# A change to a kernel

A Trainium2 kernel in raw Bass. Each change is traced through the code before it is run; then its result is given, and at the end why.

## The inputs

From the reference program:

~~~python
D_MODEL = 1024
BATCH = 1
SEQ = 256
DEPTH = 1
A_HEADS = 8
A_HEAD_DIM = 64
A_WIDTH = A_HEADS * A_HEAD_DIM
DILATED_PATTERNS = ((128, 1), (512, 4), (2048, 16))
BAND_BLOCK = 128
B_HEADS = 4
QK_NOPE_DIM = 128
QK_ROPE_DIM = 64
QK_HEAD_DIM = QK_NOPE_DIM + QK_ROPE_DIM
V_HEAD_DIM = 128
Q_LORA_RANK = 256
KV_LORA_RANK = 256
B_WIDTH = B_HEADS * V_HEAD_DIM
ROPE_THETA = 10000.0
Q_BLOCK = 128
MIX_WIDTH = A_WIDTH + B_WIDTH
IN_PROJ_WIDTH = 3 * A_WIDTH + Q_LORA_RANK + KV_LORA_RANK + QK_ROPE_DIM
NUM_BUCKETS = 32
MAX_DISTANCE = 2048
N_EXPERTS = 32
TOP_K = 4
D_FF = D_MODEL
SWIGLU_LIMIT = 7.0
SWIGLU_ALPHA = 1.702
EXPERT_BLOCK = 256
RMS_EPS = 1e-6
kernel_name = 'hybrid_dilated_mla_moe_block'
_drawn_inputs = setup_inputs
def setup_inputs(seed: int = 0) -> dict:
    key = jax.random.key(seed)
    ks = jax.random.split(key, 20)
    f32 = jnp.float32
    def nrm(k, shape, scale):
        return jax.random.normal(k, shape, f32) * scale
    def gain(k, shape):
        return 1.0 + 0.02 * jax.random.normal(k, shape, f32)
    L = DEPTH
    return {
        'x': nrm(ks[0], (BATCH, SEQ, D_MODEL), 1.0),
        'attn_norm_g': gain(ks[1], (L, D_MODEL)),
        'w_in': nrm(ks[2], (L, D_MODEL, IN_PROJ_WIDTH), D_MODEL ** -0.5),
        'a_q_norm_g': gain(ks[3], (L, A_HEAD_DIM)),
        'a_k_norm_g': gain(ks[4], (L, A_HEAD_DIM)),
        'rel_bias': nrm(ks[5], (NUM_BUCKETS, A_HEADS), 0.5),
        'q_a_norm_g': gain(ks[6], (L, Q_LORA_RANK)),
        'w_q_b': nrm(ks[7], (L, Q_LORA_RANK, B_HEADS * QK_HEAD_DIM), Q_LORA_RANK ** -0.5),
        'kv_a_norm_g': gain(ks[8], (L, KV_LORA_RANK)),
        'w_kv_b': nrm(ks[9], (L, KV_LORA_RANK, B_HEADS * (QK_NOPE_DIM + V_HEAD_DIM)), KV_LORA_RANK ** -0.5),
        'b_q_norm_g': gain(ks[10], (L, QK_HEAD_DIM)),
        'b_k_norm_g': gain(ks[11], (L, QK_HEAD_DIM)),
        'w_out': nrm(ks[12], (L, MIX_WIDTH, D_MODEL), MIX_WIDTH ** -0.5),
        'ffn_norm_g': gain(ks[13], (L, D_MODEL)),
        'router_w': nrm(ks[14], (L, D_MODEL, N_EXPERTS), D_MODEL ** -0.5),
        'router_b': nrm(ks[15], (L, N_EXPERTS), 0.01),
        'w_gate_up': nrm(ks[16], (L, N_EXPERTS, D_MODEL, 2 * D_FF), D_MODEL ** -0.5),
        'b_gate_up': nrm(ks[17], (L, N_EXPERTS, 2 * D_FF), 0.02),
        'w_down': nrm(ks[18], (L, N_EXPERTS, D_FF, D_MODEL), D_FF ** -0.5),
        'b_down': nrm(ks[19], (L, N_EXPERTS, D_MODEL), 0.02),
    }
def setup_inputs(seed=0):
    import zlib
    import numpy as np
    out = dict(_drawn_inputs(seed))
    spreads = {}
    factors = {'attn_norm_g': 3.108,
     'a_q_norm_g': 2.935,
     'a_k_norm_g': 6.662,
     'q_a_norm_g': 4.427,
     'b_q_norm_g': 3.984,
     'b_k_norm_g': 4.424,
     'b_gate_up': 5.194,
     'b_down': 21.341,
     'kv_a_norm_g': 3.209,
     'ffn_norm_g': 2.863,
     'router_b': 10.185}
    for name, (base, spread) in spreads.items():
        noise = np.random.default_rng([zlib.crc32(name.encode()), seed]).standard_normal(out[name].shape)
        drawn = base * np.exp(spread * noise) if base else spread * noise
        out[name] = jnp.asarray(drawn.astype(out[name].dtype))
    for name, factor in factors.items():
        out[name] = (out[name] * factor).astype(out[name].dtype)
    return out
~~~

## The kernel

This version passes the check below. Parts that the changes do not touch are left out, as marked.

~~~python
from contextlib import ExitStack
import numpy as np
import concourse.bass as bass
from concourse import mybir
F32 = mybir.dt.float32
BF16 = mybir.dt.bfloat16
I32 = mybir.dt.int32
ALU = mybir.AluOpType
ACT = mybir.ActivationFunctionType
AX = mybir.AxisListType.X
P = 128
SEQ, D = 256, 1024
TT = SEQ // P
KD = D // P
HALF = 512
# ... lines 16 to 22 left out
EXPERTS, TOP_K, FF = 32, 4, 1024
LIMIT, ALPHA = 7.0, 1.702
EPS = 1e-6
BUCKETS, MAX_DIST = 32, 2048
NEG = -1e30
LOW = -3e38
SLOT = 64
# ... lines 30 to 33 left out
NCHUNK, DCHUNK = 4, 2
def constants():
    eye = np.eye(P, dtype=np.float32)
    iota = np.tile(np.arange(1, 65, dtype=np.float32), (P, 1))
    before = np.triu(np.ones((P, P), np.float32), 1)
# ... lines 39 to 42 left out
    ang = np.arange(SEQ, dtype=np.float32)[:, None] * inv[None, :]
    cos, sin = np.cos(ang).astype(np.float32), np.sin(ang).astype(np.float32)
    cc = np.concatenate([cos, cos], 1).reshape(TT, P, ROPE).transpose(1, 0, 2).reshape(P, TT * ROPE)
    ss = np.concatenate([-sin, sin], 1).reshape(TT, P, ROPE).transpose(1, 0, 2).reshape(P, TT * ROPE)
# ... lines 47 to 49 left out
    c_all = np.concatenate([eye, iota, eye3, causal, cc, ss, np.zeros((P, 128), np.float32), before, ones, row, slot_expert], 1)
    d = 255 - np.arange(384)
    df = np.maximum(d, 1).astype(np.float32)
    half = BUCKETS // 2
    log_b = half + (np.log(df / half) / np.float32(np.log(MAX_DIST / half)) * half).astype(np.int32)
    bucket = np.where(d < half, np.maximum(d, 0), np.minimum(log_b, BUCKETS - 1))
# ... lines 56 to 58 left out
    c_rel = np.concatenate([onehot, np.tile(lnc, (BUCKETS, 1))], 1)
    return np.ascontiguousarray(c_all, np.float32), np.ascontiguousarray(c_rel, np.float32)
C_SMALL = P + 64 + EXPERTS
C_ALL_W = C_SMALL + 2 * P + TT * ROPE * 2 + 128 + 2 * P + 1 + EXPERTS
class Steps:
    def __init__(self, sem, names):
        self.sem, self.names, self.next = sem, list(names), 0
        assert len(set(self.names)) == len(self.names)
    def at(self, name):
        return self.names.index(name) + 1
    def done(self, name, instruction):
# ... lines 70 to 75 stand in the diff
    with ExitStack() as ctx:
        def sb(name, shape, dt=F32):
            return ctx.enter_context(nc.sbuf_tensor(name, shape, dt))
        def sem(name):
            return ctx.enter_context(nc.semaphore(name))
        ring = sb("ring", [P, 2 * KD * 2 * FF])
# ... lines 82 to 87 stand in the diff
        work = sb("work", [P, 4352])
        ident = sb("ident", [P, P])[:, :]
        iota = sb("iota", [P, 64])[:, :]
        eye3 = sb("eye3", [P, EXPERTS])[:, :]
        b_gu = sb("b_gu", [P, HALF])[:, :]
# ... lines 93 to 97 left out
        onehot = sb("onehot", [P, 2, SLOT])
# ... lines 99 to 108 left out
        GT, y_flat, xe_flat, sel_flat, selG_flat, hT, gu_flat = (wcut(n) for n in (256, 1024, 1024, 256, 256, 512, 1024))
        assert w0 == 4352
        y_sb = y_flat.rearrange("p (h n) -> p h n", h=2)
        xeT = xe_flat.rearrange("p (k j) -> p k j", k=KD)
        sel = sel_flat.rearrange("p (t j) -> p t j", t=TT)
        selG = selG_flat.rearrange("p (t j) -> p t j", t=TT)
        g_sb, u_sb = gu_flat[:, 0:512], gu_flat[:, 512:1024]
        sqw = work[:, 0:1280]
        zeros = y_flat[:, 0:HALF]
# ... lines 118 to 121 left out
        hT_last = xe_flat[:, 0:512]
        w_router = hT[:, 0:256].rearrange("p (k e) -> p k e", k=KD)
        k_rot = hT[:, 256:384].rearrange("p (t r) -> p t r", t=TT)
        gq_rope, gk_rope = hT[:, 384:448], hT[:, 448:512]
# ... lines 126 to 128 left out
        before, ones = gu_flat[:, 640:768], gu_flat[:, 768:896]
# ... lines 130 to 132 left out
        def chunks_of(g, chunks=NCHUNK, groups=GROUPS):
# ... lines 134 to 170 left out
        mixT = [late[:, 6144 + t * D:6144 + (t + 1) * D].rearrange("p (k t) -> p k t", k=KD) for t in range(TT)]
        h2T = [flat.rearrange("p (k t) -> p k t", k=KD) for flat in (xe_flat, y_flat)]
# ... lines 173 to 203 left out
        rel_pos = [rcut(TT) for _ in range(2)]
        slot_gate = [rcut(TT) for _ in range(2)]
# ... lines 206 to 213 left out
        tdist = R[0:EXPERTS, 400:400 + MORE]
        tlow = R[0:EXPERTS, 440:440 + MORE]
        table = R[:, 480:480 + 3 * MORE]
        pairs = R[:, 560:561]
# ... lines 218 to 223 stand in the diff
        jobs += [(n, "act", n) for n in ("pC0", "pE0", "pK0")]
        jobs += [(f"xT1{g}", "dve", f"xT1{g}") for g in range(2)] + [(n, "act", n) for n in ("pC1", "pE1", "pK1")]
        jobs += [("gB", "dve", "gB"), ("cT0", "dve", "cT0")]
# ... lines 227 to 238 left out
        place_of = {(t, h): (n, j) for n, (t, hs) in heads_of.items() for j, h in enumerate(hs)}
        jobs += [(n, "dve", f"s{t}h{hs[-1]}") for n, (t, hs) in heads_of.items()]
# ... lines 241 to 247 left out
        ps_gate, ps_up, ps_a, ps_b = (bank[(len(jobs) + n) % 8] for n in range(4, 8))
        jobs += [(n, "dve", n if n[:4] != "rank" else f"posr{n[4]}") for n in tail]
        tail_done = ("oP00", "oP10", "hT00", "oP01", "hT10", "hT01", "oP11a", "lg0", "oP11b", "rank0", "oP11", "hT11", "lg1", "rank1")
        job_at = {n: i for i, (n, _, _) in enumerate(jobs)}
        def bank_of(name):
            return bank[bank_at[job_at[name]]]
        gate_of, up_of, down_of = (ps_gate, ps_a), (ps_up, ps_b), (ps_up, ps_a)
        y_acc = [[bank_of(f"oP{t}{h}") for h in range(2)] for t in range(TT)]
        pe_steps, dve_steps, act_steps, pool_steps = sem("pe_steps"), sem("dve_steps"), sem("act_steps"), sem("pool_steps")
        def first_home(k):
            ps, k0 = (ps_gate, 0) if k < 2 else (ps_a, 2) if k < 6 else (ps_b, 6)
            return ps, (k - k0) * PAIR
        PE = Steps(pe_steps, list(first_done) + [n for n, _, _ in jobs[:-len(tail)] if n not in first_done] + list(tail_done) + ["cnt", "cum", "gateT", "table"])
# ... lines 261 to 289 left out
        POOL = Steps(pool_steps,
                     ["half", "px0", "px1"]
# ... lines 292 to 294 left out
        ld = {n: sem("ld_" + n) for n in ("x0", "x0b", "x1", "g_attn", "gains", "ident", "const", "wCK0", "wCK1", "wCK2", "wCK3", "wCK4", "wCK6", "wQ", "wV", "lora", "rel", "small", "wout0", "wout1",
                                          "bias_a", "b_gu", "b_dn", "gain_pk")}
        st_rev, st_bias = sem("st_rev"), sem("st_bias")
# ... lines 298 to 304 stand in the diff
        xet_first_done, xet_first_ready = sem("xet_first_done"), sem("xet_first_ready")
        gu_first, gu_half = sem("gu_first"), sem("gu_half")
        gt_done, gt_ready = sem("gt_done"), sem("gt_ready")
        gate_ready, up_ready, upgate_ready = sem("gate_ready"), sem("up_ready"), sem("upgate_ready")
# ... lines 309 to 316 stand in the diff
            return t[:, c * (KD // NCHUNK):(c + n) * (KD // NCHUNK), :]
        def gu_dram(e, c, n=1):
# ... lines 319 to 326 stand in the diff
            return DN[b][:, c * (KD // DCHUNK):(c + 1) * (KD // DCHUNK), :]
        SLABS = ((0, 1), (1, 1), (2, 1), (3, 1), (4, 2), (6, 2))
        block = ctx.enter_context(nc.Block())
        @block.sync
        def _(sp):
            w_rows = w_in[0].rearrange("(k p) n -> p k n", p=P)
            w_out_rows = w_out[0].rearrange("(k p) n -> p k n", p=P)
            sp.dma_start(xs[:, 0, 0:HALF], x[0, 0:P, 0:HALF]).then_inc(ld["x0"], 16)
            sp.dma_start(xs[:, 0, HALF:D], x[0, 0:P, HALF:D]).then_inc(ld["x0b"], 16)
            for k, n in SLABS:
                sp.dma_start(w_ce[:, k:k + n], w_rows[:, k:k + n, C_COL:IN_W]).then_inc(ld[f"wCK{k}"], 16)
                sp.dma_start(w_k[:, k:k + n], w_rows[:, k:k + n, 512:1024]).then_inc(ld[f"wCK{k}"], 16)
                if k == 4:
                    sp.dma_start(xs[:, 1, :], x[0, P:SEQ, :]).then_inc(ld["x1"], 16)
            sp.dma_start(iota, c_all[:, P:P + 64]).then_inc(ld["const"], 16)
            sp.dma_start(eye3, c_all[:, P + 64:C_SMALL]).then_inc(ld["const"], 16)
            sp.dma_start(gu_flat[:, 0:C_ALL_W - C_SMALL], c_all[:, C_SMALL:]).then_inc(ld["const"], 16)
# ... lines 344 to 347 left out
            for j in range(4):
                sp.dma_start(b_raw[j * EXPERTS:(j + 1) * EXPERTS, :], b_gate_up[0][:, j * HALF:(j + 1) * HALF]).then_inc(ld["b_gu"], 16)
            sp.dma_start(w_out_sb[0], w_out_rows[:, :, 0:HALF]).then_inc(ld["wout0"], 16)
            sp.dma_start(w_out_sb[1], w_out_rows[:, :, HALF:D]).then_inc(ld["wout1"], 16)
            for g, done in ((3, "pE1"), (0, "pK1"), (1, "pQ1")):
                sp.wait_ge(pe_steps, PE.at(done))
                for c in chunks_of(g):
                    sp.dma_start(fill(GU[0], c), gu_dram(0, c)).then_inc(gu_loaded[0][c], 16)
            for g in range(GROUPS):
                if g == 0:
                    sp.wait_ge(dve_steps, DVE.at("max12"))
                if g == 2:
                    sp.wait_ge(pe_steps, PE.at("pV1"))
                    for c in chunks_of(2):
                        sp.dma_start(fill(GU[0], c), gu_dram(0, c)).then_inc(gu_loaded[0][c], 16)
                    sp.wait_ge(pe_steps, PE.at("vB1"))
                for c in chunks_of(g):
                    sp.dma_start(fill(GU[1], c), gu_dram(1, c)).then_inc(gu_loaded[1][c], 16)
            def first_down(b, c, k0, n):
                sp.dma_start(dn_fill(b, c)[:, k0:k0 + n, :], dn_dram(b, c)[:, k0:k0 + n, :]).then_inc(dn_loaded[b], 16)
# ... lines 368 to 386 left out
            def expert(slot):
                if isinstance(slot, int):
                    return slot
                return sp.value_load(slot_e[0:1, bass.ds(slot, 1)], min_val=0, max_val=EXPERTS - 1)
            def fetch_first():
                e = [expert(b + 2) for b in range(2)]
                for c in range(NCHUNK):
                    sp.wait_ge(gu_first, c + 1)
                    sp.dma_start(fill(GU[0], c)[:, 0:1, :], gu_dram(e[0], c)[:, 0:1, :]).then_inc(gu_half, 16)
                    sp.wait_ge(gu_used, c + 1)
                    sp.dma_start(fill(GU[0], c)[:, 1:2, :], gu_dram(e[0], c)[:, 1:2, :]).then_inc(gu_loaded[0][c - c % 2], 16)
                for c in range(NCHUNK):
                    sp.wait_ge(gu_used, NCHUNK + c + 1)
                    sp.dma_start(fill(GU[1], c), gu_dram(e[1], c)).then_inc(gu_loaded[1][c - c % 2], 16)
                for n in range(2 * DCHUNK):
                    b, c = n // DCHUNK, n % DCHUNK
                    sp.wait_ge(dn_used, n + 1)
                    sp.dma_start(dn_fill(b, c), dn_dram(e[b], c)).then_inc(dn_loaded[b], 16)
            def fetch(i, fine):
                e = [expert(i * 2 + (b + 2)) for b in range(2)]
                m = 1 if fine else 2
                for b in range(2):
                    for c in range(0, NCHUNK, m):
                        sp.wait_ge(gu_used, i * (2 * NCHUNK) + (b * NCHUNK + c + m))
                        sp.dma_start(fill(GU[b], c, m), gu_dram(e[b], c, m)).then_inc(gu_loaded[b][c - c % 2], 16)
                for b in range(2):
                    if fine:
                        for c in range(DCHUNK):
                            sp.wait_ge(dn_used, i * (2 * DCHUNK) + (b * DCHUNK + c + 1))
                            sp.dma_start(dn_fill(b, c), dn_dram(e[b], c)).then_inc(dn_loaded[b], 16)
                    else:
                        sp.wait_ge(dn_used, i * (2 * DCHUNK) + (b + 1) * DCHUNK)
# ... lines 419 to 433 stand in the diff
            sp.wait_ge(dve_steps, DVE.at("main_e"))
            with sp.Fori(1, FINE) as i:
                fetch(i, True)
# ... lines 437 to 448 stand in the diff
                n = job_at[name]
                last_here = [m for m in range(n) if bank_at[m] == bank_at[n]][-1:]
                for m in last_here:
                    _, engine, step = jobs[m]
# ... lines 453 to 460 left out
            keep_busy(HALF)
            keep_busy(3 * P)
            pe.wait_ge(ld["ident"], 16)
            pe.wait_ge(ld["g_attn"], 16)
            b = begin("gA")
            PE.done("gA", nc.tensor.transpose(b[:, 0:8], gr_a, ident[0:8, 0:8]))
            def turn_in(t):
                pe.wait_ge(ld[f"x{t}"], 16)
                for g in range(2):
# ... lines 470 to 472 left out
                    for j in range(4):
                        last = nc.tensor.transpose(b[:, j * P:(j + 1) * P], xs[:, t, (4 * g + j) * P:(4 * g + j + 1) * P], ident)
# ... lines 475 to 480 left out
            def latent(t):
                pe.wait_ge(dve_steps, DVE.at(f"cT{t}"))
                for name, k0, w, n0, n in (("qba", 0, wqb, 0, 384), ("qbb", 0, wqb, 384, 384), ("kva", 2, wkvb, 0, 512), ("kvb", 2, wkvb, 512, 512)):
                    b = begin(f"{name}{t}")
                    for k in range(2):
                        last = nc.tensor.matmul(b[:, 0:n], cT[:, k0 + k, t * P:(t + 1) * P], w[:, k, n0:n0 + n], start=k == 0, stop=k == 1)
                    PE.done(f"{name}{t}", last)
            def slab(t, k0, n, banks):
                pe.wait_ge(ld[f"wCK{k0}"], 32)
                for k in range(k0, k0 + n):
                    if k % 4 == 0:
                        pe.wait_ge(dve_steps, DVE.at(f"xT{t}{k // 4}"))
                    for name, w in ((f"pC{t}", w_ce[:, k, 0:CE_HALF]), (f"pE{t}", w_ce[:, k, CE_HALF:CE_W]), (f"pK{t}", w_k[:, k, :])):
                        last = nc.tensor.matmul(banks[name][:, 0:w.shape[-1]], xT[:, k, t * P:(t + 1) * P], w, start=k == 0, stop=k == KD - 1)
# ... lines 495 to 575 left out
            for g in range(3):
                pe.wait_ge(pool_steps, POOL.at(f"n0{g}"))
# ... lines 578 to 589 left out
            for g in range(6):
                if g < 2:
                    pe.wait_ge(pool_steps, POOL.at(f"n1{g}"))
                else:
                    pe.wait_ge(dve_steps, DVE.at(f"n1{g}"))
                turn(f"P1{g}", [prob[1][:, 2 * g + j // 2, (j % 2) * P:(j % 2 + 1) * P] for j in range(4)])
            def turned(h, kt):
# ... lines 597 to 630 left out
            def logits(t, ks, b):
                for k in ks:
                    if k % 4 == 0:
                        pe.wait_ge(dve_steps, DVE.at(f"hT{t}{k // 4}"))
# ... lines 635 to 662 left out
            def gather_first(blocks, t):
                for k in blocks:
                    ps, at = first_home(k)
                    last = nc.tensor.matmul(ps[:, at:at + PAIR], hn[:, t, k * P:(k + 1) * P], sel[:, t, :], start=False, stop=t == TT - 1,
                                            skip_group_check=True)
# ... lines 668 to 679 left out
            nc.tensor.matmul(ps_gate[:, 2 * PAIR:4 * PAIR], ident, hn[:, 0, 0:SEQ], start=False, stop=True, skip_group_check=True)
# ... lines 681 to 684 left out
            def scatter():
                for t in range(TT):
                    for h in range(2):
                        nc.tensor.matmul(y_acc[t][h][:, :], GT[:, t * P:(t + 1) * P], y_sb[:, h, :],
                                         start=False, stop=False, skip_group_check=True)
            def add_bias(b):
                for u, ps in enumerate((gate_of[b], up_of[b])):
                    for h in range(2):
                        rows = slice((2 * u + h) * EXPERTS, (2 * u + h + 1) * EXPERTS)
                        nc.tensor.matmul(ps[64 * h:64 * h + 64, :], onehot[rows, b, :], b_gu[rows, :], start=False, stop=False,
                                         tile_position=(rows.start, 64 * h))
            def half_columns(w, h):
                return w.rearrange("p (q h c) -> p q h c", h=2, c=4)[:, :, h, :]
            def gate_up_rows(b, rows):
                for k in rows:
                    for u, ps in enumerate((gate_of[b], up_of[b])):
                        for h in range(2):
                            last = nc.tensor.matmul(ps[64 * h:64 * h + 64, :], xeT[:, k, b * SLOT:(b + 1) * SLOT],
                                                    half_columns(GU[b][:, k, u * FF:(u + 1) * FF], h),
                                                    start=k == 0, stop=k == KD - 1)
                return last
            def gate_up_piece(b, c):
                gate_up_rows(b, range(c * KD // NCHUNK, (c + 1) * KD // NCHUNK)).then_inc(gu_used, 1)
            def gate_up(i, b, pieces, fine=False):
                for c in pieces:
                    if c % 2 == 0:
                        pe.wait_ge(gu_loaded[b][c], i * 32 + 16 if fine else (i + 4) * 16)
                    pe.wait_ge(xet_ready, i * 2 + (1 if c < NCHUNK // 2 else 2))
                    gate_up_piece(b, c)
            def gate_up_first(b, pieces):
                for c in pieces:
                    pe.wait_ge(gu_loaded[b][c], 16)
                    pe.wait_ge(xet_ready, 1 if c < NCHUNK // 2 else 2)
                    if b == 0:
                        gate_up_rows(0, range(2 * c, 2 * c + 1)).then_inc(gu_first, 1)
                        gate_up_rows(0, range(2 * c + 1, 2 * c + 2)).then_inc(gu_used, 1)
                    else:
# ... lines 722 to 728 stand in the diff
                pe.wait_ge(h_ready, n + 1)
                for c in range(4):
                    last = nc.tensor.transpose(ps_gate[:, c * P:(c + 1) * P], g_sb[:, c * P:(c + 1) * P], ident)
                last.then_inc(t_done, 1)
            def place_rows(i):
                pe.wait_ge(sel_ready, i * 2 + 1)
                pe.wait_ge(up_ready, i * 2 + 2)
                for t in range(TT):
                    last = nc.tensor.transpose(ps_b[:, t * P:(t + 1) * P], selG[:, t, :], ident)
                last.then_inc(gt_done, 1)
            def down(b):
                for c in range(DCHUNK):
# ... lines 741 to 747 stand in the diff
                pe.wait_ge(hT_ready, i * 2 + 1)
                pe.wait_ge(dn_loaded[0], dn_count)
                down(0)
                turn_hidden(i * 2 + 1)
                pe.wait_ge(gt_ready, i + 1)
                pe.wait_ge(sel_ready, i * 2 + 2)
                gather(range(0, 4)).then_inc(xet_done, 1)
                gather(range(4, KD)).then_inc(xet_done, 1)
                pe.wait_ge(hT_ready, i * 2 + 2)
# ... lines 757 to 759 left out
                down(1)
            def first_pair():
# ... lines 762 to 766 left out
                gate_up_rows(0, range(1, 2)).then_inc(gu_used, 1)
# ... lines 768 to 777 left out
                for t in range(TT):
                    last = nc.tensor.transpose(gate_ps[:, t * P:(t + 1) * P], gate[:, t, :], ident)
# ... lines 780 to 788 left out
                turn_hidden(0)
# ... lines 790 to 792 left out
                place_rows(0)
                down_both(0, 64)
            def pair_of_experts(i, fine):
                gate_up(i, 0, range(0, 2), fine)
                pe.wait_ge(onehot_ready, i * 2 + 1)
                add_bias(0)
                gate_up(i, 0, range(2, 4), fine)
                pe.wait_ge(y_ready, i * 2 + 1)
                gate_up(i, 1, range(0, 2), fine)
                pe.wait_ge(onehot_ready, i * 2 + 2)
                add_bias(1)
                turn_hidden(i * 2)
                gate_up(i, 1, range(2, 4), fine)
                scatter()
                place_rows(i)
                down_both(i, i * 32 + 64 if fine else (i + 7) * 16)
            cnt_ps, cum_ps, table_ps = ps_b[0:EXPERTS, 0:1], ps_b[0:EXPERTS, 8:9], ps_b[:, 64:64 + 3 * MORE]
            gate_ps = ps_a[0:EXPERTS, 0:SEQ]
            pe.wait_ge(act_steps, ACTS.at("b_gu"))
            def last_pair(i):
                gate_up_last(i, 0, range(0, 2))
                pe.wait_ge(onehot_ready, i * 2 + 1)
                add_bias(0)
# ... lines 816 to 846 stand in the diff
            turns_less = pe.value_load(turns[0:1, 0:1], min_val=EXPERTS // 2 - 1, max_val=(EXPERTS + MAX_MORE) // 2 - 1)
            with pe.Fori(1, FINE + 1) as i:
                pair_of_experts(i, True)
# ... lines 850 to 864 stand in the diff
                act.wait_ge(act_steps, ACTS.at(name))
            act.dma_start(ident, c_all[:, 0:P]).then_inc(ld["ident"], 16)
            act.dma_start(gr_a, attn_norm_g[0].rearrange("(k p) -> k p", p=P)).then_inc(ld["g_attn"], 16)
            def square_x(t):
# ... lines 869 to 871 left out
                ACTS.done(f"sqx{t}", nc.scalar.activation(sq[:, 0:D], xs[:, t, :], ACT.Square, scale=float(D) ** -0.5, accum_out=r_x[:, t:t + 1]))
                own(f"sqx{t}")
            square_x(0)
            act.dma_start(rel_tab, c_rel[:, :]).then_inc(ld["rel"], 16)
# ... lines 876 to 889 left out
            def scaled(name, o, n, r):
                act.wait_ge(pe_steps, PE.at(name))
                ACTS.done(name, nc.scalar.activation(o, bank_of(name)[:, 0:n], ACT.Copy, scale=r))
# ... lines 893 to 911 left out
            act.dma_start(bias_a, bass.AP(dram_bias, P - 1, [[A_HEADS * 384 - 1, P], [384, A_HEADS], [1, SEQ]])).then_inc(ld["bias_a"], 16)
# ... lines 913 to 934 left out
            def copied(name, o, i):
# ... lines 936 to 940 left out
            for t in range(TT):
                cols = slice(t * P, (t + 1) * P)
# ... lines 943 to 962 left out
            for u in range(2):
                for h in range(2):
                    for part in range(2):
                        rows = slice((2 * u + h) * EXPERTS, (2 * u + h + 1) * EXPERTS)
# ... lines 967 to 971 left out
            def square(t, g):
                act.wait_ge(dve_steps, DVE.at(f"oP{t}{g}"))
                half = slice(g * HALF, (g + 1) * HALF)
                ACTS.done(f"sq2_{t}{g}", nc.scalar.activation(hn[:, t, half], xs[:, t, half], ACT.Square, scale=float(D) ** -0.5,
                                                              accum_out=ss_2[:, t, g:g + 1]))
            def normalise(t):
                own(f"sq2_{t}1")
                act.wait_ge(pool_steps, POOL.at(f"p2{t}"))
                ACTS.done(f"hn{t}", nc.scalar.activation(hn[:, t, :].rearrange("p (k q) -> p k q", k=KD), xs[:, t, :].rearrange("p (q k) -> p k q", k=KD),
                                                         ACT.Copy, scale=r_2[:, t:t + 1]))
# ... lines 982 to 996 left out
            nc.scalar.activation(GT[0:EXPERTS, :], ps_a[0:EXPERTS, 0:SEQ], ACT.Copy).then_inc(y_ready, 1)
# ... lines 998 to 1000 left out
            def turned_hidden(n, o):
                act.wait_ge(t_done, n + 1)
                nc.scalar.activation(o, ps_gate[:, :], ACT.Copy).then_inc(hT_ready, 1)
            def rows_placed(i):
                act.wait_ge(gt_done, i + 1)
                nc.scalar.activation(GT, ps_b[:, 0:SEQ], ACT.Copy).then_inc(gt_ready, 1)
            def expert_rows(b, n):
                act.wait_ge(dn_used, (n + 1) * DCHUNK)
                for h in range(2):
                    last = nc.scalar.activation(y_sb[64 * b:64 * b + 64, h, :], down_of[b][64 * h:64 * h + 64, :], ACT.Copy)
                last.then_inc(y_ready, 1)
            def pair_of_experts(i):
                sigmoid(0, i * 2)
                turned_hidden(i * 2, hT)
                sigmoid(1, i * 2 + 1)
                rows_placed(i)
                expert_rows(0, i * 2)
                turned_hidden(i * 2 + 1, hT)
# ... lines 1019 to 1037 stand in the diff
            with act.Fori(1, turns_less) as i:
                pair_of_experts(i)
            last_pair(turns_less)
        @block.vector
        def _(dve):
# ... lines 1043 to 1045 left out
            def ps(name, rows=P):
                dve.wait_ge(pe_steps, PE.at(name))
                return bank_of(name)[0:rows, :]
            def mean(name, r, add, times):
                DVE.done(name, V.tensor_scalar(r, r, add, times, ALU.add, ALU.mult))
            def with_gain(name, o, at, n=4):
                src = ps(name)[:, 0:512].rearrange("p (k t) -> p k t", k=4)
# ... lines 1053 to 1055 left out
            DVE.done("gA", V.tensor_copy(gains[:, 0:8], ps("gA")[:, 0:8]))
# ... lines 1057 to 1070 left out
            DVE.done("rel", V.tensor_tensor(rel_rev, ps("rel", A_HEADS)[:, 0:384], rel_tab[0:A_HEADS, 384:768], ALU.add))
# ... lines 1072 to 1074 left out
            DVE.done("gB", V.tensor_copy(gains[:, 8:24], ps("gB")[:, 0:16]))
# ... lines 1076 to 1107 left out
            for t in range(TT):
                cols = slice(t * P, (t + 1) * P)
# ... lines 1110 to 1179 left out
            def place(t):
# ... lines 1181 to 1216 left out
            def first_tokens(k0, n, done):
                ps, o = first_home(k0)
# ... lines 1219 to 1256 left out
            for t in range(TT):
                for b in range(2):
                    last = V.tensor_scalar(selG[:, t, b * SLOT:(b + 1) * SLOT], iota, pos[:, t, b:b + 1], gate[:, t, b:b + 1],
                                           ALU.is_equal, ALU.mult)
            last.then_inc(sel_ready, 1)
            dve.wait_ge(pe_steps, PE.at("table"))
            DVE.done("table", V.tensor_copy(table, ps_b[:, 64:64 + 3 * MORE]))
# ... lines 1264 to 1270 left out
            DVE.done("first_m", V.tensor_scalar(slot_first[:, EXPERTS:SLOTS], table[:, 0:MORE], -8.0 * SLOT, 8.0 * SLOT, ALU.mult, ALU.add))
            own("first_m")
            DVE.done("first", V.scalar_tensor_tensor(slot_first[:, EXPERTS:SLOTS], table[:, MORE:2 * MORE], float(SLOT), slot_first[:, EXPERTS:SLOTS], ALU.mult, ALU.add))
            def select():
                for t in range(TT):
                    for b in range(2):
                        last = V.tensor_scalar(sel[:, t, b * SLOT:(b + 1) * SLOT], iota, rel_pos[b][:, t:t + 1], None, ALU.is_equal)
                last.then_inc(sel_ready, 1)
                for t in range(TT):
                    for b in range(2):
                        last = V.tensor_scalar(selG[:, t, b * SLOT:(b + 1) * SLOT], iota, rel_pos[b][:, t:t + 1], slot_gate[b][:, t:t + 1],
                                               ALU.is_equal, ALU.mult)
                last.then_inc(sel_ready, 1)
            def hidden(b, n):
                dve.wait_ge(gu_used, (n + 1) * NCHUNK)
# ... lines 1286 to 1294 left out
            def pair_of_experts(i):
# ... lines 1296 to 1298 left out
                dve.wait_ge(gt_done, i + 1)
# ... lines 1300 to 1303 left out
            pair_of_experts(0)
            turns_less = dve.value_load(turns[0:1, 0:1], min_val=EXPERTS // 2 - 1, max_val=(EXPERTS + MAX_MORE) // 2 - 1)
            with dve.Fori(1, turns_less) as i:
# ... lines 1307 to 1321 stand in the diff
            def own(name):
                pool.wait_ge(pool_steps, POOL.at(name))
            def rotate(kind, t, o, scratch, cos, sin):
# ... lines 1325 to 1332 left out
            POOL.done("half", G.memset(minus_half[:, :], -0.5))
            own("half")
# ... lines 1335 to 1359 left out
            for b in range(2):
                G.tensor_copy(onehot[:, b, :], eye3[:, b:b + 1].to_broadcast([P, SLOT])).then_inc(onehot_ready, 1)
# ... lines 1362 to 1364 left out
            for g in range(3):
                weighted(f"n0{g}", prob[0][:, 4 * g:4 * g + 4, :], den[:, 0, 4 * g:4 * g + 4], [P, 4, P], "rden0")
            for g in range(2):
                weighted(f"n1{g}", prob[1][:, 2 * g:2 * g + 2, :], den[:, 1, 2 * g:2 * g + 2], [P, 2, SEQ], "rden10")
            pool.wait_ge(pe_steps, PE.at("vB1"))
            POOL.done("zero_G", G.memset(GT, 0.0))
# ... lines 1371 to 1374 left out
            def slot_expert(n):
                if isinstance(n, int):
                    return n
                return pool.value_load(slot_e[0:1, bass.ds(n, 1)], min_val=0, max_val=EXPERTS - 1)
            def select(b, n):
                e = slot_expert(n)
                first = slot_first[:, bass.ds(n, 1)]
                G.tensor_tensor(rel_pos[b].unsqueeze(2), pos[:, :, bass.ds(e, 1)], first.unsqueeze(1).to_broadcast([P, TT, 1]),
                                ALU.subtract).then_inc(select_steps, 1)
                G.tensor_copy(slot_gate[b].unsqueeze(2), gate[:, :, bass.ds(e, 1)]).then_inc(select_steps, 1)
            def pair_of_experts(i):
                for b in range(2):
                    select(b, i * 2 + (b + 2))
                for b in range(2):
                    e = slot_expert(i * 2 + (b + 2))
                    pool.wait_ge(gu_used, i * (2 * NCHUNK) + (b + 1) * NCHUNK)
                    G.tensor_copy(onehot[:, b, :], eye3[:, bass.ds(e, 1)].to_broadcast([P, SLOT])).then_inc(onehot_ready, 1)
# ... lines 1392 to 1394 left out
            with pool.Fori(1, turns_less) as i:
                pool.wait_ge(sel_ready, i * 2 + 1)
                pair_of_experts(i)
_INS = ['x', 'attn_norm_g', 'w_in', 'a_q_norm_g', 'a_k_norm_g', 'rel_bias', 'q_a_norm_g', 'w_q_b', 'kv_a_norm_g', 'w_kv_b',
        'b_q_norm_g', 'b_k_norm_g', 'w_out', 'ffn_norm_g', 'router_w', 'router_b', 'w_gate_up', 'b_gate_up', 'w_down', 'b_down']
def kernel(**inputs):
    import numpy as _np
    import concourse.bacc as _bacc
    from concourse import mybir as _mybir
    from concourse.bass_utils import run_bass_kernel_spmd as _run
# ... lines 1405 to 1417 stand in the diff
    return r.results[0]["out_0_dram"]
~~~

## The check

Each version is built for the chip and then run in the instruction-level simulator with its race detector on. The run must end, and the outputs must be finite and agree with the reference within bounds. A version can fail by a data race, a semaphore race, a deadlock, NaN or inf, wrong values, a read of memory that it has not written, or a refusal by the build. The simulator fills memory that was never written with NaN and refuses most reads of bytes that still belong to an earlier tile.

## Change 1, to the kernel above

~~~diff
--- before.py
+++ after.py
@@ -70,6 +70,8 @@
         assert self.names[self.next] == name, (self.names[self.next], name)
         self.next += 1
         instruction.then_inc(self.sem, 1)
+def by_column_quarters(w):
+    return w.reshape(EXPERTS, P, DCHUNK, KD // DCHUNK, 4, D // 4).transpose(0, 1, 2, 4, 3, 5).reshape(EXPERTS, P, KD * D)
 def layer_kernel(nc, x, attn_norm_g, w_in, a_q_norm_g, a_k_norm_g, rel_bias, q_a_norm_g, w_q_b, kv_a_norm_g,
                  w_kv_b, b_q_norm_g, b_k_norm_g, w_out, ffn_norm_g, router_w, router_b, w_gate_up, b_gate_up,
                  w_down, b_down, c_all, c_rel, out):
@@ -82,6 +84,8 @@
         dring = sb("dring", [P, 2 * KD * D])
         GU = [ring[:, b * KD * 2 * FF:(b + 1) * KD * 2 * FF].rearrange("p (k n) -> p k n", k=KD) for b in range(2)]
         DN = [dring[:, b * KD * D:(b + 1) * KD * D].rearrange("p (k n) -> p k n", k=KD) for b in range(2)]
+        DN_FLAT = [dring[:, b * KD * D:(b + 1) * KD * D] for b in range(2)]
+        down_w = [flat.rearrange("p (c q k n) -> p c q k n", c=DCHUNK, q=4, k=KD // DCHUNK) for flat in DN_FLAT]
         late = dring[:, KD * D:]
         xs = late[:, 4096:6144].rearrange("p (t n) -> p t n", t=TT)
         hn = sb("hn", [P, TT, D])
@@ -218,6 +222,10 @@
         PAIR = 2 * SLOT
         FINE = 3
         y_out = ring[:, 0:2 * D].rearrange("p (t n) -> p t n", t=TT)
+        GT_end = ring[:, 2 * D:2 * D + 4 * P].rearrange("p (b t n) -> p b t n", b=2, t=TT)
+        y_first = ring[:, 2 * D + 512:2 * D + 1024]
+        y_half = ring[:, 2 * D + 1024:2 * D + 1280]
+        y_quarter = [ring[:, 2 * D + 1280 + q * P:2 * D + 1408 + q * P] for q in range(2)]
         bank = [ctx.enter_context(nc.psum_tensor(f"bank{i}", [P, HALF], F32)) for i in range(8)]
         jobs = [("gA", "dve", "gA")]
         jobs += [(f"xT0{g}", "dve", f"xT0{g}") for g in range(2)] + [("rel", "dve", "rel")]
@@ -298,7 +306,8 @@
         st_out = sem("st_out")
         gu_loaded = [[sem(f"gu_loaded{b}{c}") for c in range(NCHUNK)] for b in range(2)]
         dn_loaded = [sem(f"dn_loaded{b}") for b in range(2)]
-        gu_last = [[sem(f"gu_last{b}{c}") for c in range(NCHUNK)] for b in range(2)]
+        GU_LAST = ((0, 0, 2), (0, 2, 2), (1, 0, 2), (1, 2, 1), (1, 3, 1))
+        gu_last = {(b, c): sem(f"gu_last{b}{c}") for b, c, _ in GU_LAST}
         gu_used, dn_used = sem("gu_used"), sem("dn_used")
         select_steps, sel_ready, onehot_ready = sem("select_steps"), sem("sel_ready"), sem("onehot_ready")
         xet_done, xet_ready = sem("xet_done"), sem("xet_ready")
@@ -309,8 +318,9 @@
         sig_ready, h_ready = sem("sig_ready"), sem("h_ready")
         t_done, hT_ready = sem("t_done"), sem("hT_ready")
         y_ready, y_final, out_ready = sem("y_ready"), sem("y_final"), sem("out_ready")
-        dn_last, y_last0, y_last1, out_dve = sem("dn_last"), sem("y_last0"), sem("y_last1"), sem("out_dve")
-        LAST_DOWN = tuple((0, r, 2) for r in range(0, KD, 2)) + ((1, 0, 2), (1, 2, 2)) + tuple((1, r, 1) for r in range(4, KD))
+        dn_last, y_end, out_dve, tile_added = sem("dn_last"), sem("y_end"), sem("out_dve"), sem("tile_added")
+        EIGHTH = KD * D // 8
+        LAST_DOWN = ((0, 0, 4), (0, 4, 4), (1, 0, 2), (1, 4, 2), (1, 2, 1), (1, 6, 1), (1, 3, 1), (1, 7, 0.5), (1, 7.5, 0.5))
         dn_last_loaded = [sem(f"dn_last_loaded{n}") for n in range(len(LAST_DOWN))]
         SEL_OPS = 4
         def fill(t, c, n=1):
@@ -319,8 +329,8 @@
             w = w_gate_up[e] if isinstance(e, int) else w_gate_up[bass.ds(e, 1)].rearrange("a d f -> (a d) f")
             return w.rearrange("(p k) f -> p k f", k=KD)[:, c * (KD // NCHUNK):(c + n) * (KD // NCHUNK), :]
         def dn_whole(e):
-            w = w_down[e] if isinstance(e, int) else w_down[bass.ds(e, 1)].rearrange("a d f -> (a d) f")
-            return w.rearrange("(p k) f -> p k f", p=P)
+            w = w_down[e] if isinstance(e, int) else w_down[bass.ds(e, 1)].rearrange("a p f -> (a p) f")
+            return w.rearrange("p (k n) -> p k n", k=KD)
         def dn_dram(e, c):
             return dn_whole(e)[:, c * (KD // DCHUNK):(c + 1) * (KD // DCHUNK), :]
         def dn_fill(b, c):
@@ -419,15 +429,21 @@
                         sp.dma_start(DN[b], dn_whole(e[b])).then_inc(dn_loaded[b], 16)
             def fetch_last(i):
                 e = [expert(i * 2 + (b + 2)) for b in range(2)]
-                for b in range(2):
-                    for c in range(NCHUNK):
-                        sp.wait_ge(gu_used, i * (2 * NCHUNK) + (b * NCHUNK + c + 1))
-                        sp.dma_start(fill(GU[b], c), gu_dram(e[b], c)).then_inc(gu_last[b][c], 16)
-                for n, (b, r, rows) in enumerate(LAST_DOWN):
-                    c, k = r // 4, r % 4
-                    if k == 0:
-                        sp.wait_ge(dn_used, i * (2 * DCHUNK) + b * DCHUNK + c + 1)
-                    sp.dma_start(dn_fill(b, c)[:, k:k + rows, :], dn_dram(e[b], c)[:, k:k + rows, :]).then_inc(dn_last_loaded[n], 16)
+                def gate_up(b):
+                    for _, c, m in GU_LAST[:2] if b == 0 else GU_LAST[2:]:
+                        sp.wait_ge(gu_used, i * (2 * NCHUNK) + (b * NCHUNK + c + m))
+                        sp.dma_start(fill(GU[b], c, m), gu_dram(e[b], c, m)).then_inc(gu_last[b, c], 16)
+                def down(n):
+                    b, at, size = LAST_DOWN[n]
+                    sp.wait_ge(dn_used, i * (2 * DCHUNK) + (b * DCHUNK + (2 if at >= 4 else 1)))
+                    flat = slice(int(at * EIGHTH), int((at + size) * EIGHTH))
+                    source = w_down[bass.ds(e[b], 1)].rearrange("a p f -> (a p) f")
+                    sp.dma_start(DN_FLAT[b][:, flat], source[:, flat]).then_inc(dn_last_loaded[n], 16)
+                gate_up(0)
+                down(0)
+                gate_up(1)
+                for n in range(1, len(LAST_DOWN)):
+                    down(n)
             fetch_first()
             sp.wait_ge(dve_steps, DVE.at("turns_less"))
             turns_fetch = sp.value_load(turns[0:1, 1:2], min_val=EXPERTS // 2 - 2, max_val=(EXPERTS + MAX_MORE) // 2 - 2)
@@ -437,12 +453,12 @@
             with sp.Fori(FINE, turns_fetch) as i:
                 fetch(i, False)
             fetch_last(turns_fetch)
-            for h in range(2):
-                for t in range(TT):
-                    sp.wait_ge(out_dve if h == 0 else out_ready, t + 1)
-                    half = slice(h * HALF, (h + 1) * HALF)
-                    sp.dma_start(out[0, t * P:(t + 1) * P, half], y_out[:, t, half]).then_inc(st_out, 16)
-            sp.wait_ge(st_out, 16 * 2 * TT)
+            for n, (t, n0, n1) in enumerate(((0, 0, 512), (1, 0, 512), (0, 512, 768), (1, 512, 768))):
+                sp.wait_ge(out_ready, n + 1)
+                sp.dma_start(out[0, t * P:(t + 1) * P, n0:n1], y_out[:, t, n0:n1]).then_inc(st_out, 16)
+            sp.wait_ge(out_dve, 1)
+            sp.dma_start(out[0, P:SEQ, 768:D], y_out[:, 1, 768:D]).then_inc(st_out, 16)
+            sp.wait_ge(st_out, 16 * 6)
         @block.tensor
         def _(pe):
             def begin(name):
@@ -722,7 +738,8 @@
                         gate_up_piece(1, c)
             def gate_up_last(i, b, pieces):
                 for c in pieces:
-                    pe.wait_ge(gu_last[b][c], 16)
+                    if (b, c) in gu_last:
+                        pe.wait_ge(gu_last[b, c], 16)
                     pe.wait_ge(xet_ready, i * 2 + (1 if c < NCHUNK // 2 else 2))
                     gate_up_piece(b, c)
             def turn_hidden(n):
@@ -741,7 +758,7 @@
                     for k in range(4):
                         o = k * P + c * SLOT
                         for h in range(2):
-                            last = nc.tensor.matmul(down_of[b][64 * h:64 * h + 64, :], hT[:, o:o + SLOT], DN[b][:, c * 4 + k, h * HALF:(h + 1) * HALF],
+                            last = nc.tensor.matmul(down_of[b][64 * h:64 * h + 64, :], hT[:, o:o + SLOT], down_w[b][:, c, 2 * h:2 * h + 2, k, :],
                                                     start=c == 0 and k == 0, stop=c == DCHUNK - 1 and k == 3)
                     last.then_inc(dn_used, 1)
             def down_both(i, dn_count):
@@ -816,31 +833,85 @@
                 gate_up_last(i, 0, range(2, 4))
                 pe.wait_ge(y_ready, i * 2 + 1)
                 scatter()
+                place_last(i)
+                turn_hidden(i * 2)
+                pe.wait_ge(hT_ready, i * 2 + 1)
+                pe.wait_ge(dn_last_loaded[0], 16)
+                down_first(0)
+                pe.wait_ge(gt_ready, i + 1)
                 gate_up_last(i, 1, range(0, 2))
                 pe.wait_ge(onehot_ready, i * 2 + 2)
                 add_bias(1)
-                turn_hidden(i * 2)
                 gate_up_last(i, 1, range(2, 4))
-                pe.wait_ge(hT_ready, i * 2 + 1)
-                down_last(0, range(0, 6), ps_up, hT)
+                pe.wait_ge(dn_last_loaded[1], 16)
+                down_first(1).then_inc(dn_last, 1)
                 turn_hidden(i * 2 + 1)
-                place_rows(i)
-                down_last(0, range(6, 8), ps_up, hT)
-                pe.wait_ge(gt_ready, i + 1)
+                pe.wait_ge(y_end, 1)
+                for t in range(TT):
+                    for h in range(2):
+                        place = slice(64 * h, 64 * h + 64)
+                        nc.tensor.matmul(y_acc[t][h][:, :], GT_end[place, 0, t, :], y_first[place, :], start=False, stop=False, skip_group_check=True)
                 pe.wait_ge(hT_ready, i * 2 + 2)
-                down_last(1, range(0, 8), ps_b, hT_last)
-            def down_last(b, rows, ps, h_sb):
-                for r in rows:
-                    c, k = r // 4, r % 4
-                    for n, (piece_b, piece_r, _) in enumerate(LAST_DOWN):
-                        if (piece_b, piece_r) == (b, r):
-                            pe.wait_ge(dn_last_loaded[n], 16)
-                    o = k * P + c * SLOT
+                for c in range(DCHUNK):
+                    pe.wait_ge(dn_last_loaded[2 + c], 16)
+                    last = down_half(c)
+                last.then_inc(dn_last, 1)
+                pe.wait_ge(dn_last_loaded[4], 16)
+                down_quarter(ps_b, 2, 0, range(0, 4))
+                pe.wait_ge(y_end, 2)
+                add_rows(0, 0, 256, y_half)
+                pe.wait_ge(dn_last_loaded[5], 16)
+                down_quarter(ps_b, 2, 1, range(0, 4)).then_inc(dn_last, 1)
+                pe.wait_ge(dn_last_loaded[6], 16)
+                down_quarter(ps_a, 3, 0, range(0, 4))
+                pe.wait_ge(y_end, 3)
+                add_rows(1, 0, 128, y_quarter[0])
+                for n in range(2):
+                    pe.wait_ge(dn_last_loaded[7 + n], 16)
+                    last = down_quarter(ps_a, 3, 1, range(2 * n, 2 * n + 2))
+                last.then_inc(dn_last, 1)
+                pe.wait_ge(y_end, 4)
+                add_rows(1, 256, 128, y_quarter[1])
+            def hidden_rows(h_sb, c, k):
+                return h_sb[:, k * P + c * SLOT:k * P + (c + 1) * SLOT]
+            def down_first(c):
+                for k in range(4):
                     for h in range(2):
-                        last = nc.tensor.matmul(ps[64 * h:64 * h + 64, :], h_sb[:, o:o + SLOT], DN[b][:, r, h * HALF:(h + 1) * HALF],
-                                                start=r == 0, stop=r == KD - 1)
-                if rows[-1] == KD - 1:
-                    last.then_inc(dn_last, 1)
+                        last = nc.tensor.matmul(ps_up[64 * h:64 * h + 64, :], hidden_rows(hT, c, k), down_w[0][:, c, 2 * h:2 * h + 2, k, :],
+                                                start=c == 0 and k == 0, stop=c == 1 and k == 3)
+                return last
+            def down_half(c):
+                for k in range(4):
+                    for g in range(2):
+                        last = nc.tensor.matmul(ps_a[64 * g:64 * g + 64, 0:256], hidden_rows(hT_last, c, k), down_w[1][:, c, g, k, :],
+                                                start=c == 0 and k == 0, stop=c == 1 and k == 3)
+                return last
+            def down_quarter(ps, q, c, rows):
+                for k in rows:
+                    for g in range(2):
+                        last = nc.tensor.matmul(ps[64 * g:64 * g + 64, 0:P], hidden_rows(hT_last, c, k), down_w[1][:, c, q, k, g * P:(g + 1) * P],
+                                                start=c == 0 and k == 0, stop=c == 1 and k == 3)
+                return last
+            def place_last(i):
+                pe.wait_ge(sel_ready, i * 2 + 1)
+                for b in range(2):
+                    for t in range(TT):
+                        for g in range(2):
+                            o = (b * TT + t) * P
+                            last = nc.tensor.matmul(ps_b[64 * g:64 * g + 64, o:o + P], selG[:, t, b * SLOT:(b + 1) * SLOT], ident, start=True, stop=True)
+                last.then_inc(gt_done, 1)
+            def add_rows(h, n0, n, y):
+                for turned in range(2):
+                    for g in range(2):
+                        t = g if turned == 0 else 1 - g
+                        place = slice(64 * g, 64 * g + 64)
+                        last = nc.tensor.matmul(y_acc[t][h][:, n0 + g * n:n0 + (g + 1) * n], GT_end[place, 1, t, :], y[place, :],
+                                                start=False, stop=True, skip_group_check=True)
+                        if turned == 0:
+                            last.then_inc(tile_added, 1)
+                    if turned == 0:
+                        pe.wait_ge(tile_added, 2 * (1 + h + (n0 > 0)))
+                last.then_inc(y_final, 1)
             first_pair()
             pe.wait_ge(gu_half, 16 * NCHUNK)
             pe.wait_ge(dve_steps, DVE.at("turns_less"))
@@ -850,15 +921,6 @@
             with pe.Fori(FINE + 1, turns_less) as i:
                 pair_of_experts(i, False)
             last_pair(turns_less)
-            for h, copied in ((0, y_last0), (1, y_last1)):
-                for q in range(2):
-                    pe.wait_ge(copied, 2 + q)
-                    cols = slice(q * 256, (q + 1) * 256)
-                    for t in range(TT):
-                        last = nc.tensor.matmul(y_acc[t][h][:, cols], GT[:, t * P:(t + 1) * P], y_sb[:, h, cols],
-                                                start=False, stop=True, skip_group_check=True)
-                        if q == 1:
-                            last.then_inc(y_final, 1)
         @block.scalar
         def _(act):
             def own(name):
@@ -1019,19 +1081,21 @@
                 expert_rows(1, i * 2 + 1)
             def last_pair(i):
                 sigmoid(0, i * 2)
+                act.wait_ge(gt_done, i + 1)
+                nc.scalar.activation(GT_end, ps_b[:, :].rearrange("p (b t n) -> p b t n", b=2, t=TT), ACT.Copy).then_inc(gt_ready, 1)
                 turned_hidden(i * 2, hT)
                 sigmoid(1, i * 2 + 1)
+                act.wait_ge(dn_last, 1)
+                nc.scalar.activation(y_first, ps_up[:, :], ACT.Copy).then_inc(y_end, 1)
                 turned_hidden(i * 2 + 1, hT_last)
-                rows_placed(i)
-                act.wait_ge(dn_last, 1)
-                nc.scalar.activation(y_sb[0:64, 0, :], ps_up[0:64, :], ACT.Copy).then_inc(y_last0, 1)
-                act.wait_ge(dn_last, 2)
-                for q in range(2):
-                    cols = slice(q * 256, (q + 1) * 256)
-                    nc.scalar.activation(y_sb[64:128, 0, cols], ps_b[0:64, cols], ACT.Copy).then_inc(y_last0, 1)
-                for t in range(TT):
-                    act.wait_ge(y_final, TT + t + 1)
-                    nc.scalar.activation(y_out[:, t, HALF:D], y_acc[t][1][:, :], ACT.Copy).then_inc(out_ready, 1)
+                for n, (h, n0, n1) in enumerate(((0, 0, 512), (1, 0, 256))):
+                    act.wait_ge(y_final, n + 1)
+                    for t in range(TT):
+                        nc.scalar.activation(y_out[:, t, h * HALF + n0:h * HALF + n1], y_acc[t][h][:, n0:n1], ACT.Copy).then_inc(out_ready, 1)
+                act.wait_ge(y_final, 3)
+                nc.scalar.activation(y_out[:, 0, 768:D], y_acc[0][1][:, 256:HALF], ACT.Copy).then_inc(out_ready, 1)
+                act.wait_ge(out_ready, 5)
+                act.dma_start(out[0, 0:P, 768:D], y_out[:, 0, 768:D]).then_inc(st_out, 16)
             pair_of_experts(0)
             act.wait_ge(dve_steps, DVE.at("turns_less"))
             turns_less = act.value_load(turns[0:1, 0:1], min_val=EXPERTS // 2 - 1, max_val=(EXPERTS + MAX_MORE) // 2 - 1)
@@ -1307,15 +1371,11 @@
                 pair_of_experts(i)
             for b in range(2):
                 hidden(b, turns_less * 2 + b)
-            dve.wait_ge(dn_last, 1)
-            V.tensor_copy(y_sb[0:64, 1, :], ps_up[64:128, :]).then_inc(y_last1, 1)
-            dve.wait_ge(dn_last, 2)
-            for q in range(2):
-                cols = slice(q * 256, (q + 1) * 256)
-                V.tensor_copy(y_sb[64:128, 1, cols], ps_b[64:128, cols]).then_inc(y_last1, 1)
-            for t in range(TT):
-                dve.wait_ge(y_final, t + 1)
-                V.tensor_copy(y_out[:, t, 0:HALF], y_acc[t][0][:, :]).then_inc(out_dve, 1)
+            for n, (y, ps) in enumerate(((y_half, ps_a), (y_quarter[0], ps_b), (y_quarter[1], ps_a))):
+                dve.wait_ge(dn_last, 2 + n)
+                V.tensor_copy(y, ps[:, 0:y.shape[-1]]).then_inc(y_end, 1)
+            dve.wait_ge(y_final, 3)
+            V.tensor_copy(y_out[:, 1, 768:D], y_acc[1][1][:, 256:HALF]).then_inc(out_dve, 1)
         @block.gpsimd
         def _(pool):
             G = nc.gpsimd
@@ -1405,13 +1465,15 @@
     nc = _bacc.Bacc("TRN2", target_bir_lowering=False, num_devices=1, dynamic_dma_scratch_size=1024)
     c_all, c_rel = constants()
     arrays, args = {}, []
-    for name, a in [(n, inputs[n]) for n in _INS] + [("c_all", c_all), ("c_rel", c_rel)]:
+    laid = {n: inputs[n] for n in _INS}
+    laid["w_down"] = by_column_quarters(_np.asarray(inputs["w_down"])[0])
+    for name, a in [*laid.items(), ("c_all", c_all), ("c_rel", c_rel)]:
         a = _np.ascontiguousarray(a)
         arrays[f"in_{name}_dram"] = a
         args.append(nc.dram_tensor(f"in_{name}_dram", a.shape, _mybir.dt.from_np(a.dtype), kind="ExternalInput").ap())
     args.append(nc.dram_tensor("out_0_dram", (1, SEQ, D), _mybir.dt.float32, kind="ExternalOutput").ap())
     for i, name in enumerate(_INS):
-        if name in ("w_gate_up", "w_down"):
+        if name == "w_gate_up":
             args[i] = args[i][0]
     layer_kernel(nc, *args)
     r = _run(nc, [arrays], core_ids=[0])
~~~

### Trace

1. Hunks in order.
   - `by_column_quarters` re-lays `w_down` on the host.
   - `DN_FLAT` and `down_w` are new views of dring.
   - `GT_end`, `y_first`, `y_half` and `y_quarter` are new views of ring columns 2048 to 3583.
   - `GU_LAST` replaces the eight gu_last semaphores with five.
   - `y_end` and `tile_added` are new; `y_last0/1` go. `LAST_DOWN` has nine entries.
   - `dn_whole` reads the new layout. `fetch_last` and the output DMAs are re-cut.
   - `gate_up_last` waits only on existing keys. `down` uses `down_w`.
   - The last pair is rewritten on PE, ACT and DVE. The PE tail loop is removed.
   - The host call passes `w_down` as [32, 128, 8192].

2. Layout. Host row d = p*8 + c*4 + k and column q*256 + n go to p, then (c q k n). `down_w` splits the same 8192 columns with c=2, q=4, k=4, n=256, so they agree. `down_w[b][:, c, 2 * h:2 * h + 2, k, :]` yields columns h*512 to h*512+511 as 2x256 for a 512-wide output. `half_columns` already feeds such a three-dimensional moving operand. Is a first-pair chunk consumed before its whole layout is in? `down_both(0, 64)` waits `dn_loaded[0]` for `dn_count`, so for b=0 whole-chunk order no longer matters. The wait for b=1 is left out; it is not guessed at.

3. `LAST_DOWN` units: EIGHTH = 1024, so `at` = 4c+q.
   - Pieces 0 and 1 are b=0 with c=0 and c=1.
   - Pieces 2 and 3 are q0-1 of c=0 and c=1.
   - Pieces 4 and 5 are q2, and piece 6 is q3 of c=0.
   - Pieces 7 and 8 are q3 of c=1 with k 0-1 and k 2-3.

   PE waits 0, 1, then `2 + c`, 4, 5, 6, and `7 + n` before rows `2 * n` to `2 * n + 1`. Each read has its piece. Refill waits are `dn_used` i*4 + b*2 + 1 or 2, the previous pair's use of that chunk.

4. gate_up loads: (0,0,2), (0,2,2), (1,0,2), (1,2,1), (1,3,1). `gate_up_last` at c=1 finds no key, and c=0 has waited for both chunks; c=3 of b=0 likewise. The refill bounds are c+m = 2, 4, 2, 3, 4 on top of i*8 + b*4. SP now places `down(0)` before `gate_up(1)`. Its wait is on the previous pair's `down`, which needs nothing from the last fetch, so no cycle forms.

5. Do the new ring views lie over live data? Columns 0 to 3583 are k=0 and k=1 of GU[0]. `GT_end` is written after `gt_done`, whose matmul follows `gate_up_last(i, 0, range(2, 4))` on PE. The Trainium skill's TensorE page says MATMULs complete in program order, so GU[0] has been read. The later views are written later still.

6. `place_last` writes ps_b. The previous pair's copy of ps_b is closed by its `gt_ready` wait in `down_both`, and the previous up values by its hidden and hT chain. `sel_ready` i*2+1 is the count `place_rows` uses. Each write, 64 partitions by 128 columns at o = 0, 128, 256, 384, has start=True and accumulates nothing, so bit clearing is harmless. Both partition halves hold selG transposed. PE waits `gt_ready` i+1 before gate_up for b=1 reuses ps_b.

7. `down_first(0)` writes ps_up after `hT_ready` i*2+1, which follows hidden(0). ps_a is free from `y_ready` i*2+1, which counts both earlier `expert_rows`. hT stays intact because the second hidden goes to `hT_last` over xeT, whose readers precede `turn_hidden(i * 2 + 1)`. ps_gate is reused only after `hT_ready` i*2+1. The ACT waits gt_done, t_done, dn_last 1 and t_done are met in PE order.

8. Can `y_end` be met by the wrong increment? ACT gives 1. DVE's first copy waits dn_last 2, which PE issues after `y_end` 1. The next counts come after dn_last 3 and 4, and PE waits `y_end` 2 before it can issue dn_last 3. The sequence is strictly chained. `tile_added` waits are 2, 4, 6 against two increments per `add_rows`.

9. Arithmetic. `y_first` partitions 64h hold columns of half h; `y_acc[t][h]` receives them through `GT_end[place, 0, t]`. `y_half` group g holds columns g*256, added at n0 + g*256. The quarters add at 0 + g*128 and 256 + g*128 of half 1. Every column of both token tiles receives b=1 once.

10. Row tiles: `y_first` uses partitions 0-63 only for h=0 banks and 64-127 only for h=1 banks. `add_rows` first uses two banks, then swaps after `tile_added`. Between calls, `y_end` depends on later completed matmuls. No two row tiles meet in one bank.

11. ps_a: DVE copies it into `y_half`, and PE rewrites ps_a with `down_quarter(ps_a, 3, 0...)` only after `y_end` 2. The third DVE copy waits dn_last 4. These close.

12. y_acc[t][1]: ACT, after `y_final` 2, copies columns 0:256. PE later runs `add_rows(1, 256, 128, y_quarter[1])` into columns 256:512 of the same bank. Does anything order them? PE waits only `dn_last_loaded[7 + n]`, `y_end` 4 and `tile_added`; none includes `out_ready`. The bytes are disjoint and start=False clears no bits, so values are safe. By the skill's PSUM page, two engines in one bank and quadrant at once collide, so this stays an open hazard. In time, after `y_final` 2, PE still has two DMA pieces to await, eight matmuls and a DVE copy, against two short ACT copies; overlap is unlikely, though not excluded.

13. Outputs: SP waits out_ready 1 to 4 for (0,h0), (1,h0), (0,512:768), (1,512:768), which is ACT's order. ACT sends 0,768:1024 after out_ready 5, and SP sends 1,768:1024 after out_dve. That is six DMAs against `16 * 6`. At the end ACT reads y_acc[0][1] and DVE reads y_acc[1][1], different banks.

14. Weighing: counts, layout, lifetimes and waits close on the printed lines. The riskiest new access is ACT's copy of y_acc[t][1][:, 0:256] beside PE's later write of that bank. It closes by bytes, through columns `n0 + g * n` from 256, and only by likely timing for the bank. The forecast is a pass, with a bank conflict as the main alternative.

Verdict before the run: it passes the check (chance of passing: 66 in 100).

### Result

The version failed with a data race.

~~~text
PsumBankConflict: PSUM bank conflict (core 0): PE WRITE(bank7) and the earlier Activation READ(bank7) both use PSUM bank 7, partitions 0-31, and nothing orders them: the earlier instruction is Activation instruction #253 and engine PE is only synchronized with Activation instructions through #250.
Prior Instruction I-2134 : ACT Activation wait:S[y_final]>=2 out=[dt.float32@ring_set+512:[[32768, 128], [1, 256]]] in=[dt.float32@bank7_set:[[512, 128], [1, 256]], 0, 1, 0] func=ActivationFunctionType.Copy  update:S[out_ready]++1
Current Instruction I-1832 :  PE Matmult wait:S[y_end]>=4 out=[dt.float32@bank7_set+256:[[512, 128], [1, 128]]] in=[dt.float32@ring_set+3456:[[32768, 64], [1, 128]], dt.float32@ring_set+2304:[[32768, 64], [1, 128]]] start_tensor_calc=False stop_tensor_calc=True tile_size=(64, 128) tile_position=(0, 0)  update:S[tile_added]++1
~~~

## Trying a fix

Step 12 found it. Activation #253, `y_final` 2, writes ring+512, so it reads `y_acc[0][1]`, bank7; the PE write at bank7+256 waits `y_end` 4, and PE is ordered only through #250. PE must wait `out_ready` 4, covering both token tiles, before `add_rows(1, 256, 128, y_quarter[1])`.

~~~diff
--- before.py
+++ after.py
@@ -872,4 +872,5 @@
                 last.then_inc(dn_last, 1)
                 pe.wait_ge(y_end, 4)
+                pe.wait_ge(out_ready, 4)
                 add_rows(1, 256, 128, y_quarter[1])
             def hidden_rows(h_sb, c, k):
~~~

Counts 3 and 4 of `out_ready` are ACT's reads of the two half-1 banks, so both finish before PE writes them. They need only `y_final` 2, already issued, so no cycle forms. Count 5 follows `y_final` 3, hence this wait. DVE's read of `y_acc[1][1]` after `y_final` 3 is now also ordered behind ACT's read of that bank. The remaining risk is a second fault in the rewritten tail, or one resting on left-out lines. Chance of passing: 85 in 100.

The patched version passed the check.

The pass confirms that the missing ACT-to-PE order was the fault; no chip ran the patched version. The wait cures it. It gives up the overlap of the last add with ACT's half-1 copies, and the t=0 add also waits for the t=1 copy, which count 3 would not ask. No run tested separately that it also orders DVE's read of `y_acc[1][1]` behind ACT's.

## Why change 1 failed

The rule is in the Trainium skill's PSUM page: two engines must not be in one bank and quadrant at once, even at disjoint columns. A TensorE write against a ScalarE read there was measured to raise `PSUM_COLLISION`, with reads mostly wrong. On a chip the harm comes when the two accesses overlap; that was not run here. Before the change, ACT waited for `y_final` to reach `TT + t + 1`, past PE's last write to the bank.

The trace in hindsight. Step 12 reached the pair exactly: it noted that none of PE's waits "includes `out_ready`" and cited the bank-and-quadrant rule. Its inference from disjoint bytes and `start=False`, "so values are safe", is false: a read that collides can return wrong values although its columns are not the ones written. It then judged the gap by time, "overlap is unlikely, though not excluded", and step 14 let the access close "by bytes" and "only by likely timing for the bank". The check's race detector asks whether anything orders the accesses, and the result counts this PSUM bank conflict as a data race. Duration could not close it.

Walking PE's waits after `y_final` 2 (`dn_last_loaded[7 + n]`, `y_end` 4, `tile_added`) shows that each comes from SP's DMAs, DVE or PE itself. The time estimate was also loose: ACT may still have both half-0 copies queued ahead.

The "different banks" of step 13 is true of the two final copies, but overlooks a second open pair. DVE reads `y_acc[1][1][:, 256:HALF]` after `y_final` 3 alone, and in the failing version nothing orders ACT's earlier copy of columns 0:256 of that same bank before it; two engines' reads of one bank and quadrant collide as well. In the patched version `y_final` 3 comes after PE's wait for `out_ready` 4, which counts that ACT copy, so the same wait closes this pair.

To carry over. When a PSUM bank is copied out in column pieces, take each pair of accesses by two different engines to the same bank and quadrant, two reads included, and look for a chain of waits that orders one after the other. The chain may be direct or run through a third engine, and one wait can cover several later accesses. Disjoint columns and a long expected gap do not replace that order.
